# A change to a kernel

A Trainium2 kernel in raw Bass. Each change is traced through the code before it is run; then its result is given, and at the end why.

## The inputs

From the reference program:

~~~python
D_MODEL = 1024
BATCH = 1
SEQ = 256
DEPTH = 2
HEAD_DIM = 64
MIX_WIDTH = D_MODEL
GROUP_WIDTH = MIX_WIDTH // 2
N_HEADS = GROUP_WIDTH // HEAD_DIM
CONV_WIDTH = 31
MOBA_BLOCK = 256
MOBA_TOPK = 3
MOBA_Q_CHUNK = 32
NSA_KV_HEADS = 2
NSA_KV_WIDTH = NSA_KV_HEADS * HEAD_DIM
NSA_CMP_LEN = 32
NSA_CMP_STRIDE = 16
NSA_CMP_HIDDEN = 256
NSA_SEL_BLOCK = 64
NSA_TOPN = 16
NSA_WINDOW = 512
NSA_Q_CHUNK = 64
NSA_FORCE = 1e4
SWA_KV_HEADS = 2
SWA_KV_WIDTH = SWA_KV_HEADS * HEAD_DIM
SWA_WINDOW = 128
BAND_Q_BLOCK = 128
EPS = 1e-6
NEG = -1e30
TINY = 1e-30
EVEN_SIZES = (GROUP_WIDTH, GROUP_WIDTH, GROUP_WIDTH, GROUP_WIDTH, GROUP_WIDTH, GROUP_WIDTH, GROUP_WIDTH)
ODD_SIZES = (GROUP_WIDTH, NSA_KV_WIDTH, NSA_KV_WIDTH, NSA_KV_WIDTH, NSA_KV_WIDTH, NSA_KV_WIDTH,
             NSA_KV_WIDTH, 3 * N_HEADS, GROUP_WIDTH, GROUP_WIDTH, SWA_KV_WIDTH, SWA_KV_WIDTH, GROUP_WIDTH)
EVEN_IN = sum(EVEN_SIZES)
ODD_IN = sum(ODD_SIZES)
CHUNK = 64
MIX_WIDTH_2 = D_MODEL
D_FF = 2816
def setup_inputs(seed=0):
    out = dict(first_inputs(seed))
    for name, value in second_inputs(seed + 1).items():
        if name != "x":
            out[name + "_2"] = value
    return out
def setup_inputs(seed=0):
    import zlib
    import numpy as np
    out = dict(_drawn_inputs(seed))
    spreads = {}
    factors = {'norm_g': 2.797,
     'a_conv_b': 2.84,
     'a_ln_g': 5.279,
     'a_ln_b': 6.472,
     'b_qnorm_g': 8.0,
     'b_knorm_g': 8.0,
     'c_qnorm_g': 8.0,
     'c_knorm_cmp_g': 43.163,
     'c_knorm_slc_g': 8.0,
     'c_knorm_win_g': 8.0,
     'c_pos_k': 8.0,
     'c_pos_v': 43.056,
     'c_k_b1': 8.0,
     'c_k_b2': 35.782,
     'c_v_b1': 42.148,
     'c_v_b2': 25.993,
     'd_qnorm_g': 8.0,
     'd_knorm_g': 8.0,
     'd_sinks': 47.624,
     'a0_2': 20.44,
     'k_k_2': 200.0,
     'ln_x_b_2': 200.0,
     'ffn1_norm_2': 7.391,
     'mix_norm_2': 2.989,
     'w_lora_up_2': 8.0,
     'a_lora_up_2': 4.396,
     'k_a_2': 8.0,
     'r_k_2': 3.867,
     'ln_x_w_2': 45.834,
     'ffn2_norm_2': 7.537}
    for name, (base, spread) in spreads.items():
        noise = np.random.default_rng([zlib.crc32(name.encode()), seed]).standard_normal(out[name].shape)
        drawn = base * np.exp(spread * noise) if base else spread * noise
        out[name] = jnp.asarray(drawn.astype(out[name].dtype))
    for name, factor in factors.items():
        out[name] = (out[name] * factor).astype(out[name].dtype)
    return out
~~~

## The kernel

This version passes the check below. Parts that the changes do not touch are left out, as marked.

~~~python
from contextlib import ExitStack
import numpy as np
import concourse.bass as bass
from concourse import mybir
ALU = mybir.AluOpType
ACT = mybir.ActivationFunctionType
F32 = mybir.dt.float32
F32R = mybir.dt.float32r
AX_X = mybir.AxisListType.X
P = 128
T = 256
D = 1024
KT = D // P
NTT = T // P
DFF = 2816
FT = DFF // P
HD = 64
# ... lines 18 to 21 left out
CH = 64
NCH = T // CH
# ... lines 24 to 33 left out
class Columns:
    def __init__(self):
        self.at, self.n = {}, 0
    def add(self, name, width):
        self.at[name] = (self.n, width)
# ... lines 39 to 62 left out
    same = lambda s: (i // s) == (j // s)
# ... lines 64 to 71 left out
    row, col = i % CH, np.arange(CH)[None, :]
# ... lines 73 to 81 left out
    half = HD // 2
# ... lines 83 to 145 left out
    one = lambda a: cols_tile(a, slice(0, P))
# ... lines 147 to 171 left out
PLAN = [("even", 0), ("odd", 0)] + [(k, l) for l in range(2) for k in ("ffn1", "mix", "ffn2")]
# ... lines 173 to 204 left out
def norm_gains(x):
    of = {"even": "norm_g", "odd": "norm_g", "ffn1": "ffn1_norm_2", "mix": "mix_norm_2", "ffn2": "ffn2_norm_2"}
    rows = [x[of[kind]][1 if kind == "odd" else l] for kind, l in PLAN]
# ... lines 208 to 232 left out
def split_plan(kind):
    last = {}
    for n, (first, tiles, _) in enumerate(jobs_of(kind)):
        for t in range(first, first + tiles):
            last[t] = n
    tiles = sorted(last)
# ... lines 239 to 243 left out
SPLIT = {kind: split_plan(kind) for kind in ("even", "odd", "mix")}
# ... lines 245 to 263 left out
        self.order, self.first, self.last, self.tile = order, first, last, tile
# ... lines 265 to 275 left out
def build(nc, x_in, stream, params, csts, bias_in, lora_in, gains_in, taps_in, vb2, sinks, out):
    ctx = ExitStack()
    with ctx:
        def sb(name, *shape):
            return ctx.enter_context(nc.sbuf_tensor(name, [P, *shape], F32))
        def flat(ap):
            return ap.rearrange("p a b -> p (a b)")
        names = {}
        def sem(name):
            if name not in names:
                names[name] = ctx.enter_context(nc.semaphore(name))
            return names[name]
        PS = ctx.enter_context(nc.psum_tensor("PS", [P, 8, 512], F32))
# ... lines 289 to 292 left out
        YT = sb("yT", KT, T)
# ... lines 294 to 297 left out
        lora = sb("lora", 2 * 512)
# ... lines 299 to 304 left out
        def cst(name, lo=0, n=None):
            o, w = CST.at[name]
            return CSTt[:, o + lo:o + (w if n is None else lo + n)]
        ident = cst("ident")
# ... lines 309 to 336 left out
        def row_of(part, i):
            o = ROW_AT[i % len(ROW_AT)] + part * D
# ... lines 339 to 351 left out
        PT = lora[:, 0:2 * SPAN].rearrange("p (a b) -> p a b", a=2)
# ... lines 353 to 357 left out
        V = at(NTT, 512)
# ... lines 359 to 368 left out
        gates = at(NTT, 24)
# ... lines 370 to 385 left out
        Lab, LakT, LrbT, LrkT = (at(2, NH, CH) for _ in range(4))
        XI = at(2, NH, CH)
        YI = at(2, 4, P)
        GI = at(2, NH, CH // 2)
        RS = at(3, 2, P)
# ... lines 391 to 395 left out
        chunk_end = at(4, NCH)
# ... lines 397 to 399 left out
        wg = at(2, T)
        twd = at(T)
# ... lines 402 to 404 left out
        AW = at(NTT, NH, 2, HD)
        Kwtok = at(NTT, 256)
# ... lines 407 to 415 left out
        en = at(4, T)
        ep = at(4, T)
        qR, kR = at(2, T), at(2, T)
        Vret = at(NTT, 512)
# ... lines 420 to 422 left out
        by_token = lambda a: flat(a).rearrange("p (t n) -> p t n", t=NTT)
        Btok, Ktok, Vtok = by_token(kS), by_token(YT[:, 0:4, :]), by_token(kkr)
        qW, kW = aS[:, 0:2, :], aS[:, 2:4, :]
        STm = flat(kh).rearrange("p (e j c n) -> p e j c n", e=2, j=2, c=2)
        def place_of(j, e):
            return 4 * e + j
        def half(q):
            return slice(q * CH, (q + 1) * CH)
# ... lines 431 to 440 stand in the diff
            return ap.unsqueeze(2).broadcast_to([ap.shape[0], ap.shape[1], n])
        def rep(ap, n):
            return ap.unsqueeze(1).broadcast_to([ap.shape[0], n, ap.shape[1]])
        def banks(a, n=2):
            return PS[:, a:a + n, :].rearrange("p a b -> p (a b)")
        def chunks_of(a, g):
            return banks(a).rearrange("p (q m t) -> p m q t", q=2, t=CH)[:, 4 * g:4 * g + 4]
        def bank2(a, w):
# ... lines 449 to 458 left out
            def wait(self, n):
                self.eng.wait_ge(self.sem, n)
# ... lines 461 to 468 left out
        def _(sp):
            for t in range(NTT):
# ... lines 471 to 476 left out
            for n, (kind, l, tile0, jb0, f0, hn0) in enumerate(PHASES):
                if kind.startswith("ffn"):
                    turns_ = (FT if n + 1 < len(PHASES) else FT - SS) // SS
                    with sp.Fori(0, turns_) as it:
                        for c in range(SS):
                            for part in range(3):
                                t = tile0 + 3 * c + part
                                if part < 2:
                                    sp.wait_ge(sem("gu_lo"), it * (2 * SS) + (2 * (f0 + c) + part + 1))
# ... lines 486 to 508 left out
            for t in range(NTT):
                sp.wait_ge(sem("out_made"), t + 1)
                sp.dma_start(out[t * P:(t + 1) * P, :], xn[:, t, :]).then_inc(sem("out_stored"), 16)
            sp.wait_ge(sem("out_stored"), 16 * NTT)
# ... lines 513 to 517 left out
        def _(pool):
# ... lines 519 to 527 left out
            pool.wait_ge(sem("x_loaded"), 16 * NTT)
# ... lines 529 to 533 left out
            for n in range(1, len(PHASES) + 1):
                gain(n)
                for l in range(2):
                    m = [i for i, p in enumerate(PHASES) if p[:2] == ("mix", l)][0]
                    if n == arena_free(m):
# ... lines 539 to 541 left out
                        pool.dma_start(lora[:], lora_in[l]).then_inc(sem("lora_loaded"), 16)
        @block.tensor
        def _(pe):
# ... lines 545 to 604 left out
            def attention(kind, qs, ks, between, fill=lambda s: None):
                pairs = attention_pairs(kind)
                u0, p0, n = UNIT0[kind], PAIR0[kind], len(pairs)
                def scores(s):
# ... lines 609 to 611 left out
                    for span, tq, keys in ((slice(0, P), slice(0, P), slice(0, P)),
                                           (slice(P, SPAN), slice(P, T), slice(0, T))):
                        for e in range(2):
                            rows = slice(e * HD, (e + 1) * HD)
# ... lines 616 to 704 left out
            def odd_layer(tile0, jb0, hn0, n):
# ... lines 706 to 773 left out
                def compressed_turned():
                    pe.wait_ge(sem("pc_made"), 1)
                    for e in range(2):
                        for t in range(NTT):
                            ins = pe.transpose(PS[:, 3, (2 * e + t) * P:(2 * e + t + 1) * P],
                                               SC[:, e, t].rearrange("p a b -> p (a b)"), ident)
                    ins.then_inc(sem("pct_made"), 1)
                def between(s):
# ... lines 782 to 784 left out
                    elif s == 1:
                        pe.wait_ge(sem("kc_passed"), 1)
                        pe.matmul(PS[:, 2, 0:NCMP], cst("blk"), kcsq[:, 0:NCMP], start=True, stop=True)\
# ... lines 788 to 816 left out
                attention("odd", {"qc": Q1, "qd": Q2},
                          {"slc": lambda j, rows: KSW[rows, 0, :], "win": lambda j, rows: KSW[rows, 1, :],
                           "swa": lambda j, rows: KD[rows, :]}, between)
# ... lines 820 to 822 left out
            def ffn(tile0, f0, n):
                def gate_up(i):
                    s = i % SS
                    for part in range(2):
                        if i == 0:
                            pe.wait_ge(sem("gu_lo"), 2 * f0 + part + 1)
                        for k in range(KT):
                            if i == 0 and part == 0:
                                hT_ready(n, k)
                            u, b = 3 * s + part, 4 + 2 * s + part
                            pe.matmul(PS[:, b, :], Wh[:, u, k, :], HT2[:, k], start=(k == 0), stop=(k == KT - 1),
                                      skip_group_check=True)
                            ins = pe.matmul(PS[:, b, 0:T], Wl[:, u, k, :], Hh[:, k, :], start=False, stop=(k == KT - 1),
                                            skip_group_check=True)
                        ins.then_inc(sem(("gate_made", "gu_made")[part]), 1)
                def down(i, start, stop):
                    s = i % SS
                    w = [a[:, 3 * s + 2].rearrange("p a b -> p (a b)") for a in (Wh, Wl)]
                    for t in range(NTT):
                        for half in range(2):
                            cols = slice(half * 512, (half + 1) * 512)
# ... lines 844 to 869 left out
                down(FT - 1, False, True)
                pe.wait_ge(sem("acc_made"), 4 * n + 4)
                pe.sem_inc(sem("down_made"), 1)
            def mixer(l, tile0, jb0, n):
                J = lambda i: job("mix", tile0, jb0, i)
                J(0)
                J(1)
                J(2)
# ... lines 878 to 890 stand in the diff
                    ins = pe.matmul(PS[:, 4 + j // 2, (j % 2) * T:(j % 2 + 1) * T], lora[:, 512 + P * j:512 + P * (j + 1)],
                                    sgd[:, :], start=True, stop=True)
                ins.then_inc(sem("g_made"), 1)
                J(4)
                pe.wait_ge(sem("a_made"), l + 1)
                pe.wait_ge(sem("kksq_made"), l + 1)
                for j in range(2):
                    ins = pe.matmul(PS[:, 6 + j, :], cst("blk"), flat(kksq[:, 2 * j:2 * j + 2, :]),
# ... lines 899 to 903 left out
                pe.matmul(PS[:, 0, :], cst("swap"), flat(qR[:]), start=True, stop=True).then_inc(sem("rot_made"), 1)
                pe.matmul(PS[:, 3, :], cst("swap"), flat(kR[:]), start=True, stop=True).then_inc(sem("rot_made"), 1)
                J(10)
                def turned(i):
                    src, b = (em, csum, en, vS)[i], 4 + 2 * (i % 2)
                    if i >= 2:
                        pe.wait_ge(sem("tok_copied"), 4 * l + i - 1)
                    for c2 in range(NTT):
                        for j in range(4):
                            ins = pe.transpose(PS[:, b + c2, j * P:(j + 1) * P],
                                               src[:, j, c2 * P:(c2 + 1) * P], ident)
# ... lines 915 to 925 left out
                for c2 in range(NTT):
                    for j in range(2):
                        ins = pe.transpose(PS[:, 3, (2 * c2 + j) * P:(2 * c2 + j + 1) * P],
                                           kW[:, j, c2 * P:(c2 + 1) * P], ident)
                ins.then_inc(sem("kw_made"), 1)
                for j in range(2):
                    for c2 in range(NTT):
                        cc = slice(c2 * P, (c2 + 1) * P)
                        for e in range(2):
                            rows = slice(e * HD, (e + 1) * HD)
                            ins = pe.matmul(PS[:, 1 + e, (2 * j + c2) * P:(2 * j + c2 + 1) * P],
                                            kR[rows, j, cc], qR[rows, j, cc], start=True, stop=True)
                            if j == 1 and c2 == NTT - 1:
# ... lines 939 to 942 left out
                for c in range(3):
                    c2, q = c // 2, c % 2
                    rows = slice(q * CH, (q + 1) * CH)
                    for j in range(2):
                        for e in range(2):
                            ins = pe.matmul(PS[e * HD:(e + 1) * HD, 4 + c, j * P:(j + 1) * P],
                                            Kwtok[rows, c2, (2 * j + e) * HD:(2 * j + e + 1) * HD],
                                            Vret[rows, c2, (2 * e + j) * P:(2 * e + j + 1) * P],
                                            start=True, stop=True)
                    ins.then_inc(sem("kv_made"), 1)
                pe.wait_ge(sem("st_masked"), 2 * l + 2)
                pe.wait_ge(sem("rk_made"), l + 1)
                for j in range(2):
                    ins = pe.matmul(PS[:, 2 + j, :], cst("blk"), flat(sw[:, 2 * j:2 * j + 2, :]), start=True, stop=True)
# ... lines 957 to 975 stand in the diff
                    for i, (lhs, rhs) in enumerate(prods):
                        m = 5 * g + i
                        b = 4 + 2 * (m % 2)
                        if m >= 2:
                            pe.wait_ge(sem("l_masked"), 10 * l + m - 1)
                        for j in range(4):
                            o = j * CH
                            for q in range(2):
                                tokens = slice(g * P + q * CH, g * P + (q + 1) * CH)
                                for e in range(2):
                                    rows = slice(e * HD, (e + 1) * HD)
                                    ins = pe.matmul(PS[half(q), b + e, o:o + CH], lhs[rows, j, tokens],
                                                    rhs[rows, j, tokens], start=True, stop=True)
                        ins.then_inc(sem("l_made"), 1)
                    if g == 0:
                        pe.wait_ge(sem("bonus_made"), l + 1)
                        pe.wait_ge(sem("osq_made"), l + 1)
                        for e in range(2):
                            ins = pe.matmul(PS[:, 2 + e, :], cst("ones"), flat(Osq[:, 2 * e:2 * e + 2, :]),
# ... lines 995 to 997 left out
                for g in range(2):
                    pe.wait_ge(sem("l_masked"), 10 * l + 5 * g + 3)
                    for j in range(4):
                        for e in range(2):
                            h = 2 * j + e
                            for q in range(2):
                                ins = pe.matmul(PS[half(q), 2 + g, h * HD:(h + 1) * HD],
                                                LakT[half(q), g, place_of(j, e), :],
                                                Vtok[half(q), g, h * HD:(h + 1) * HD], start=True, stop=True)
                    ins.then_inc(sem("w1_made"), 1)
                pe.wait_ge(sem("l_masked"), 10 * l + 10)
                for s in range(INV_STEPS):
                    for g in range(2):
                        pe.wait_ge(sem("xi_made"), 2 * l * (INV_STEPS + 1) + 2 * s + g + 1)
                        later = later_columns(XI[:, g], 2 << s)
                        for j in range(4):
                            for e in range(2):
                                o = (2 * e + j // 2) * P
                                for q in range(2):
                                    ins = pe.matmul(PS[half(j % 2), 4 + 2 * g + q, o:o + CH // 2],
# ... lines 1018 to 1021 left out
                        for m in range(4):
                            ins = pe.transpose(PS[:, g, m * P:(m + 1) * P], pairs[:, m], ident)
                        ins.then_inc(sem("yi_made"), 1)
                    for g in range(2):
# ... lines 1026 to 1028 left out
                        for m in range(4):
                            for q in range(2):
                                for a in range(2):
                                    ins = pe.matmul(PS[half(q), 4 + 2 * g + a, m * P:m * P + CH // 2],
                                                    YI[half(a), g, m, q * CH:(q + 1) * CH],
                                                    GI[half(a), g, 4 * q + m, :], start=True, stop=True)
                        ins.then_inc(sem("xg_made"), 1)
                pe.wait_ge(sem("w1_copied"), 2 * l + 2)
                for g in range(2):
                    pe.wait_ge(sem("xi_made"), 2 * l * (INV_STEPS + 1) + 2 * INV_STEPS + g + 1)
                    for h in range(NH):
                        for q in range(2):
                            ins = pe.matmul(PS[half(q), 2 * g + h // 4, (h % 4) * P:(h % 4 + 1) * P],
# ... lines 1042 to 1067 stand in the diff
                def reads(g):
                    for j in range(4):
                        for q in range(2):
                            for e in range(2):
                                h, o = 2 * j + e, (4 * g + j) * CH
                                ins = pe.matmul(PS[half(e), q, o:o + CH], AU[g][half(q), 0, h * HD:(h + 1) * HD],
                                                LrbT[half(q), g, place_of(j, e), :], start=True, stop=True)
                    ins.then_inc(sem("rp_made"), 1)
                def local(g):
                    for j in range(4):
                        for part in range(2):
                            for q in range(2):
                                for e in range(2):
                                    h, o = 2 * j + e, (4 * g + j) * CH
                                    lhs = AU[g][half(q), 1] if part == 0 else Vtok[half(q), g]
                                    ins = pe.matmul(PS[half(e), 2 + q, o:o + CH], lhs[:, h * HD:(h + 1) * HD],
                                                    (LrbT, LrkT)[part][half(q), g, place_of(j, e), :],
# ... lines 1085 to 1112 stand in the diff
                    ins = pe.matmul(PS[:, 4 + j, :], cst("blk"), flat(Yl[:, 2 * j:2 * j + 2, :]), start=True, stop=True)
                ins.then_inc(sem("gn_sum"), 1)
                def y_wait(k):
                    if k == 5:
                        pe.wait_ge(sem("ysq_made"), l + 1)
                        for j in range(2):
                            ins = pe.matmul(PS[:, 6 + j, :], cst("blk"), flat(sw[:, 2 * j:2 * j + 2, :]),
                                            start=True, stop=True)
                        ins.then_inc(sem("gn_sum"), 1)
# ... lines 1122 to 1133 left out
        def _(act):
# ... lines 1135 to 1137 left out
            def rstd(n):
                act.preload_act_table_set("natural_log_exp_and_others")
                for t in range(NTT):
                    if n:
                        act.wait_ge(sem("x_made"), 4 * (n - 1) + 2 * t + 2)
                    elif t == 0:
                        act.wait_ge(sem("x_loaded"), 16 * NTT)
                    done.wait(done(act.activation(flat(HTt[:, 4 * t:4 * t + 4, :]), X[:, t, :], ACT.Square,
                                                  accum_out=stat[:, t:t + 1])))
                    done.wait(done(act.activation(stat[:, 2 + t:3 + t], stat[:, t:t + 1], ACT.Ln,
                                                  scale=1.0 / D, bias=cst("eps"))))
                    act.activation(stat[:, 4 + t:5 + t], stat[:, 2 + t:3 + t], ACT.Exp, scale=-0.5)\
                       .then_inc(sem("rstd_made"), 1)
            def hT_split(n):
                for i in range(4):
                    act.wait_ge(sem("xT_made"), 4 * n + i + 1)
                    half, cols = slice(4 * (i % 2), 4 * (i % 2) + 4), slice((i // 2) * P, (i // 2 + 1) * P)
# ... lines 1155 to 1157 left out
            def split_to(count):
                tiles, last, _ = SPLIT[now["kind"]]
                for q in range(now["done"], count):
                    tile = now["tile0"] + tiles[q]
                    act.wait_ge(*loaded(tile))
                    if q >= RING:
                        act.wait_ge(sem("job_made"), now["jb0"] + last[tiles[q - RING]] + 1)
# ... lines 1165 to 1195 left out
            def inv_root(dst, src, scale, bias=None, out_scale=None):
                done.wait(done(act.activation(dst, src, ACT.Ln, scale=scale, bias=cst("eps") if bias is None else bias)))
# ... lines 1198 to 1203 left out
            def attention(kind, hook):
                pairs = attention_pairs(kind)
                u0, n = UNIT0[kind], len(pairs)
                for s in range(n + 1):
                    if s < n:
# ... lines 1209 to 1212 left out
                        for e in range(2):
                            for t, span in enumerate((slice(0, P), slice(P, SPAN))):
# ... lines 1215 to 1403 left out
            def mixer(l, jb0, ph):
# ... lines 1405 to 1415 left out
                act.activation(sgd[:, :], wg[:, 1, :], ACT.Sigmoid).then_inc(sem("lora_in"), 1)
                raw_copy(1)
                raw_copy(2)
                act.wait_ge(sem("zw_made"), l + 1)
# ... lines 1420 to 1423 left out
                act.wait_ge(sem("za_made"), l + 1)
# ... lines 1425 to 1440 left out
                act.activation(flat(en), flat(csum), ACT.Exp, scale=KAPPA).then_inc(sem("decay_exp"), 1)
# ... lines 1442 to 1445 left out
                act.activation(flat(sw), flat(sw), ACT.Exp, scale=-0.5, bias=cst("kkb")).then_inc(sem("kkrs_made"), 1)
                act.activation(flat(kR), job_made(jb0, 8), ACT.Copy).then_inc(sem("job_out"), 1)
                for n in (9, 10):
                    act.activation(Vret[:, n - 9, :], job_made(jb0, n), ACT.Copy).then_inc(sem("job_out"), 1)
# ... lines 1450 to 1475 left out
                for e in range(2):
                    act.wait_ge(sem("oret_made"), 2 * l + e + 1)
# ... lines 1478 to 1509 left out
                inv_root(flat(aS), banks(6), 1.0 / HD, cst("lneps")).then_inc(sem("gn_rs_made"), 1)
# ... lines 1511 to 1534 left out
        def _(dve):
# ... lines 1536 to 1557 left out
            def split_to(count):
                tiles, last, _ = SPLIT[now["kind"]]
# ... lines 1560 to 1586 left out
            def add_to_x(n, factor):
                for t in range(NTT):
                    for half in range(2):
                        dve.wait_ge(sem("acc_made"), 4 * n + 2 * t + half + 1)
                        cols = slice(half * 512, (half + 1) * 512)
                        dve.scalar_tensor_tensor(X[:, t, cols], PS[:, 2 * t + half, :], factor, X[:, t, cols],
                                                 ALU.mult, ALU.add).then_inc(sem("x_made"), 1)
# ... lines 1594 to 1601 left out
            def attention(kind, pair_done, hook):
                pairs = attention_pairs(kind)
                u0, p0, n = UNIT0[kind], PAIR0[kind], len(pairs)
                for s in range(n + 3):
                    if s < n:
# ... lines 1607 to 1610 left out
                        dve.scalar_tensor_tensor(S[:, r], DIST[:, c.table], c.slope, PS[:, 4:6, 0:SPAN],
                                                 ALU.mult, ALU.add).then_inc(sem("s_biased"), 1)
# ... lines 1613 to 1622 left out
                    if 1 <= s <= n:
                        c, r = pairs[s - 1], (s - 1) % 3
                        dve.wait_ge(sem("exp_made"), u0 + s)
                        if c.table == 2:
                            done.wait(done(dve.tensor_tensor(den[:, r], den[:, r], sexp[:, r], ALU.add)))
# ... lines 1628 to 1642 left out
            def even_layer(jb0, hn0, ph):
                o = PAR.at["conv_w"][0]
                def gated(p):
# ... lines 1646 to 1649 left out
                    for c in (2 * p, 2 * p + 1):
                        dve.tensor_scalar(conv[:, c, :], hpad[:, c, 0:T], par("conv_w", c, 1), par("conv_b", c, 1),
                                          ALU.mult, ALU.add).then_inc(sem(f"conv_step{p}"), 1)
                def taps(p, a, b):
                    with dve.Fori(a, b) as k:
                        for c in (2 * p, 2 * p + 1):
                            dve.wait_ge(sem(f"conv_step{p}"), k * 2 + (c % 2 - 1))
                            dve.scalar_tensor_tensor(conv[:, c, :], hpad[:, c, bass.ds(k, T)],
                                                     PARt[:, bass.ds(k * 4 + (o + c), 1)], conv[:, c, :],
                                                     ALU.mult, ALU.add).then_inc(sem(f"conv_step{p}"), 1)
# ... lines 1660 to 1679 left out
                def hook(s):
                    if s < 4:
                        taps(1, second + 2 * s, second + 2 * s + 2)
                    elif s == 5:
# ... lines 1684 to 1686 left out
                        dve.tensor_tensor(flat(conv), banks(2), flat(conv), ALU.add).then_inc(sem("conv_whole"), 1)
# ... lines 1688 to 1704 left out
                dve.tensor_tensor(conv, conv, rep(lnrs, 4), ALU.mult).then_inc(sem("conv_normed"), 1)
# ... lines 1706 to 1713 left out
            def odd_layer(jb0, hn0, ph):
# ... lines 1715 to 1734 left out
                done.wait(done(dve.tensor_scalar(gates, gates, 1.0, None, ALU.add)))
                done.wait(done(dve.reciprocal(gates, gates)))
                sc = SC.rearrange("p e t j n -> p (e t j) n")[:, :, 0:NCMP]
                def hook(s):
                    if s == 0:
                        dve.wait_ge(sem("vc_made"), 1)
                        done.wait(done(dve.tensor_scalar(kcb[:, 0:NCMP], PS[:, 2, 0:NCMP], par("k_b2"), None, ALU.add)))
# ... lines 1742 to 1744 left out
                        for j in range(4):
                            rows = slice(32 * j, 32 * j + 32)
# ... lines 1747 to 1760 left out
                    elif s == 4:
# ... lines 1762 to 1770 left out
                        dve.tensor_tensor(sc, sc, bc(smax, NCMP), ALU.subtract).then_inc(sem("sc_passed"), 1)
                    elif s == 5:
# ... lines 1773 to 1780 left out
                        done.wait(done(dve.tensor_reduce(ssum, sc, AX_X, ALU.add)))
# ... lines 1782 to 1787 left out
                        dve.tensor_tensor(sc, sc, bc(srec, NCMP), ALU.mult).then_inc(sem("pc_made"), 1)
# ... lines 1789 to 1813 left out
            def split_gu(tile0, f0, i, it=None, parts=(0, 1)):
                for part in parts:
                    dve.wait_ge(sem("gu_hi"), turns(it, 2 * FLOOP, 2 * (f0 + i) + part + 1))
# ... lines 1817 to 1852 left out
            def mixer(l, jb0, ph):
# ... lines 1854 to 1891 left out
                done.wait(done(dve.scalar_tensor_tensor(flat(kh), flat(kh), 1.0, flat(kS), ALU.add, ALU.mult)))
# ... lines 1893 to 1902 left out
                dve.tensor_tensor(flat(csum), flat(csum), flat(en), ALU.mult)
                dve.scalar_tensor_tensor(flat(em), flat(kkr), -1.0, flat(em), ALU.mult, ALU.mult)
                k = done(dve.tensor_tensor(flat(en), flat(en), flat(kh), ALU.mult))
                done.wait(k)
                done.wait(done(dve.tensor_copy(chunk_end, ep.rearrange("p j (c t) -> p j c t", c=NCH)[:, :, :, CH - 1])))
                dve.tensor_tensor(flat(ep), flat(ep), flat(rS), ALU.mult).then_inc(sem("tilde_made"), 1)
                for i, (a, s_) in enumerate(((qW, "sinq"), (kW, "sink"))):
                    dve.wait_ge(sem("rot_made"), 2 * l + i + 1)
                    dve.tensor_tensor(a, PS[:, 3 * i, :].rearrange("p (j t) -> p j t", j=2),
                                      rep(cst(s_), 2), ALU.mult).then_inc(sem("rot_read"), 1)
# ... lines 1913 to 1915 left out
                for a, c_ in ((qR, "cosq"), (kR, "cosk")):
                    k = done(dve.tensor_tensor(a, a, rep(cst(c_), 2), ALU.mult))
                done.wait(k)
                dve.wait_ge(sem("rot_read"), 2 * l + 2)
                for a, turned in ((qR, qW), (kR, kW)):
                    k = done(dve.tensor_tensor(a, a, turned, ALU.add))
                done.wait(k)
                dve.tensor_tensor(flat(qW), flat(qR), cst("QW"), ALU.mult)
                dve.tensor_tensor(flat(kW), flat(kR), cst("KW"), ALU.mult).then_inc(sem("ret_qk_made"), 1)
                dm = cst("DM").rearrange("p (e j n) -> p e j n", e=2, j=2)
                for e in range(2):
                    dve.wait_ge(sem("st_made"), 2 * l + e + 1)
                    for j in range(2):
                        ins = dve.tensor_tensor(STm[:, e, j], PS[:, 1 + e, 256 * j:256 * j + 256]
                                                .rearrange("p (c n) -> p c n", c=2), rep(dm[:, e, j, :], 2), ALU.mult)
                    ins.then_inc(sem("st_masked"), 1)
                for c in range(3):
                    dve.wait_ge(sem("kv_made"), 3 * l + c + 1)
                    kv = PS[:, 4 + c, 0:256].rearrange("p (j n) -> p j n", j=2)
                    if c == 0:
                        dve.tensor_copy(RS[:, 0], kv).then_inc(sem("rstate_made"), 1)
                    else:
                        dve.wait_ge(sem("rstate_made"), 3 * l + c)
                        for j in range(2):
                            ins = dve.scalar_tensor_tensor(RS[:, c, j, :], RS[:, c - 1, j, :], cst("g64", j, 1),
                                                           kv[:, j, :], ALU.mult, ALU.add)
# ... lines 1942 to 1946 left out
                for g in range(2):
                    for i, (dst, mask) in enumerate(dsts):
# ... lines 1949 to 1952 left out
                        dve.tensor_tensor(d, PS[:, b:b + 2, 0:4 * CH].rearrange("p e (j n) -> p e j n", j=4),
                                          rep(cst(mask), 4).unsqueeze(1).broadcast_to([P, 2, 4, CH]), ALU.mult)\
                           .then_inc(sem("l_masked"), 1)
                for g in range(2):
                    dve.wait_ge(sem("l_masked"), 10 * l + 5 * g + 1)
                    dve.tensor_tensor(XI[:, g], XI[:, g], rep(cst("I64"), NH), ALU.add).then_inc(sem("xi_made"), 1)
                gated = []
                def retention(part):
                    heads = slice(2 * (part % 2), 2 * (part % 2) + 2)
                    if part < 2:
# ... lines 1963 to 1966 left out
                    else:
                        done.wait(gated[part - 2])
# ... lines 1969 to 1972 left out
                def output_factors(j):
                    dve.wait_ge(sem("bonus_made"), l + 1)
                    dve.wait_ge(sem("g_copied"), l + 1)
                    dve.scalar_tensor_tensor(vS[:, j, :], vS[:, j, :], p_("ln_b", j), gS[:, j, :], ALU.add, ALU.mult)
                    return done(dve.tensor_scalar(gS[:, j, :], gS[:, j, :], p_("ln_w", j), None, ALU.mult))
                for s in range(INV_STEPS):
                    for g in range(2):
# ... lines 1980 to 1982 left out
                        dve.tensor_tensor(GI[:, g], bank2(4 + 2 * g, P)[:, :, 0:CH // 2], rep(cst(f"M{4 << s}"), NH),
                                          ALU.mult).then_inc(sem("gi_masked"), 1)
                    if s < 4:
                        factors_made = output_factors(s)
                    for g in range(2):
                        dve.wait_ge(sem("xg_made"), 2 * (INV_STEPS * l + s) + g + 1)
                        later = later_columns(XI[:, g], 2 << s).rearrange("p (s a) b i -> p s a b i", a=2)
                        more = banks(4 + 2 * g).rearrange("p (a s n) -> p s a n", a=2, n=P)[:, :, :, 0:CH // 2]                            .rearrange("p s a (b i) -> p s a b i", i=2 << s)
                        dve.tensor_tensor(later, later, more, ALU.add).then_inc(sem("xi_made"), 1)
                for g in range(2):
                    dve.wait_ge(sem("au_made"), 2 * l + g + 1)
# ... lines 1994 to 2026 stand in the diff
                row_lo(ph, 0)
                y_lo(ph, 0)
                y_lo(ph, 1)
                row_lo(ph, 1)
                dve.wait_ge(sem("yl_copied"), 2 * l + 2)
                dve.wait_ge(sem("ys_made"), l + 1)
                for jj in range(2):
                    ys = PS[:, jj, :].rearrange("p (j t) -> p j t", j=2)[:, :, CH:T]
                    yl = Yl[:, 2 * jj:2 * jj + 2, CH:T]
                    ins = dve.tensor_tensor(yl, yl, ys, ALU.add)
# ... lines 2037 to 2039 left out
                dve.scalar_tensor_tensor(flat(Yl), banks(4), -1.0 / HD, flat(Yl), ALU.mult, ALU.add)\
# ... lines 2041 to 2044 left out
                for h in range(2):
                    hh = slice(2 * h, 2 * h + 2)
# ... lines 2047 to 2049 left out
                    dve.tensor_tensor(flat(YT[:, hh, :]), y, flat(vS[:, hh, :]), ALU.add)\
# ... lines 2051 to 2071 left out
            for t in range(NTT):
# ... lines 2073 to 2091 left out
~~~

## The check

Each version is built for the chip and then run in the instruction-level simulator with its race detector on. The run must end, and the outputs must be finite and agree with the reference within bounds. A version can fail by a data race, a semaphore race, a deadlock, NaN or inf, wrong values, a read of memory that it has not written, or a refusal by the build. The simulator fills memory that was never written with NaN and refuses most reads of bytes that still belong to an earlier tile.

## Change 1, to the kernel above

~~~diff
--- before.py
+++ after.py
@@ -431,10 +431,9 @@
         def later_columns(a, s):
             return a.rearrange("p m (b two i) -> p m b two i", two=2, i=s)[:, :, :, 1, :]
         AU = [flat(a).rearrange("p (a n) -> p a n", a=2) for a in (em, csum)]
-        Mt = flat(en).rearrange("p (c j n) -> p c j n", c=2, n=P)
+        Mt = flat(en)[:, 0:2 * 4 * HD].rearrange("p (c j n) -> p c j n", c=2, n=HD)
         aw = AW.rearrange("p a b c d -> p (a b c d)")
-        Sst3 = aw[:, 0:3 * 4 * P].rearrange("p (c j n) -> p c j n", c=3, j=4)
-        EM = aw[:, 3 * 4 * P:4 * 4 * P].rearrange("p (j n) -> p j n", j=4)
+        Sst3 = aw[:, 0:3 * 4 * HD].rearrange("p (c j n) -> p c j n", c=3, j=4)
         RpT = rS
         Yl = kh
         def bc(ap, n):
@@ -878,13 +877,12 @@
                 pe.wait_ge(sem("lora_loaded"), 16 * (l + 1))
                 pe.wait_ge(sem("lora_in"), l + 1)
                 for j in range(4):
-                    ins = pe.matmul(PS[:, 4 + j // 2, (j % 2) * T:(j % 2 + 1) * T], lora[0:HD, P * j:P * (j + 1)],
-                                    twd[0:HD, :], start=True, stop=True)
-                ins.then_inc(sem("zw_made"), 1)
-                for j in range(4):
-                    ins = pe.matmul(PS[:, 6 + j // 2, (j % 2) * T:(j % 2 + 1) * T], lora[HD:P, P * j:P * (j + 1)],
-                                    wg[HD:P, 0, :], start=True, stop=True)
-                ins.then_inc(sem("za_made"), 1)
+                    zw = pe.matmul(PS[:, 4 + j // 2, (j % 2) * T:(j % 2 + 1) * T], lora[0:HD, P * j:P * (j + 1)],
+                                   twd[0:HD, :], start=True, stop=True)
+                    za = pe.matmul(PS[:, 6 + j // 2, (j % 2) * T:(j % 2 + 1) * T], lora[HD:P, P * j:P * (j + 1)],
+                                   wg[HD:P, 0, :], start=True, stop=True)
+                zw.then_inc(sem("zw_made"), 1)
+                za.then_inc(sem("za_made"), 1)
                 J(3)
                 pe.wait_ge(sem("sw_made"), l + 1)
                 for j in range(4):
@@ -957,19 +955,19 @@
                 ins.then_inc(sem("rks_made"), 1)
                 pe.wait_ge(sem("job_out"), jb0 + 13)
                 pe.wait_ge(sem("rstate_made"), 3 * l + 3)
-                for e in range(2):
-                    rows = slice(e * HD, (e + 1) * HD)
-                    for j in range(2):
-                        for c2 in range(NTT):
-                            o = PS[:, e, j * T + c2 * P:j * T + (c2 + 1) * P]
-                            pe.matmul(o, Vret[:, c2, (2 * e + j) * P:(2 * e + j + 1) * P], STm[:, e, j, c2, :],
+                for j in range(2):
+                    for c2 in range(NTT):
+                        for e in range(2):
+                            pe.matmul(PS[:, e, j * T + c2 * P:j * T + (c2 + 1) * P],
+                                      Vret[:, c2, (2 * e + j) * P:(2 * e + j + 1) * P], STm[:, e, j, c2, :],
                                       start=True, stop=False)
-                            for q in range(2):
-                                c = 2 * c2 + q
-                                if c:
-                                    ins = pe.matmul(o[:, q * CH:(q + 1) * CH], RS[rows, c - 1, j, :],
-                                                    qW[rows, j, c * CH:(c + 1) * CH], start=False, stop=(q == 1))
-                    ins.then_inc(sem("oret_made"), 1)
+                        for c in range(max(2 * c2, 1), 2 * c2 + 2):
+                            for e in range(2):
+                                rows = slice(e * HD, (e + 1) * HD)
+                                ins = pe.matmul(PS[:, e, j * T + c * CH:j * T + (c + 1) * CH], RS[rows, c - 1, j, :],
+                                                qW[rows, j, c * CH:(c + 1) * CH], start=False, stop=(c % 2 == 1))
+                                if (j, c) == (1, 3):
+                                    ins.then_inc(sem("oret_made"), 1)
                 prods = ((csum, em), (em, csum), (en, em), (csum, ep), (en, ep))
                 for g in range(2):
                     cc = slice(g * P, (g + 1) * P)
@@ -1042,26 +1040,36 @@
                                             XI[half(q), g, place_of(h // 2, h % 2), :],
                                             AW[half(q), g, h].rearrange("p a b -> p (a b)"), start=True, stop=True)
                     ins.then_inc(sem("au_made"), 1)
-                def own(c, b, last):
-                    g, q = c // 2, c % 2
+                def own(chunks):
                     for j in range(4):
-                        o = PS[:, b, j * P:(j + 1) * P]
-                        pe.matmul(o, Btok[half(q), g, j * P:(j + 1) * P], AU[g][half(q), 1, j * P:(j + 1) * P],
-                                  start=(j == 0), stop=False, skip_group_check=True)
-                        ins = pe.matmul(o, Ktok[half(q), g, j * P:(j + 1) * P], Vtok[half(q), g, j * P:(j + 1) * P],
-                                        start=False, stop=last, skip_group_check=True)
-                    return ins
+                        for part in range(2):
+                            for c, b, last in chunks:
+                                g, q = c // 2, c % 2
+                                for e in range(2):
+                                    h = slice((2 * j + e) * HD, (2 * j + e + 1) * HD)
+                                    lhs = (Btok, Ktok)[part][half(q), g, h]
+                                    rhs = (AU[g][half(q), 1, h], Vtok[half(q), g, h])[part]
+                                    ins = pe.matmul(PS[half(e), b, j * HD:(j + 1) * HD], lhs, rhs,
+                                                    start=(j == 0 and part == 0), stop=(last and part == 1),
+                                                    skip_group_check=True)
+                                if last and part == 1 and j == 3:
+                                    ins.then_inc(sem("state_sum"), 1)
                 def carried(c, b):
                     for j in range(4):
-                        ins = pe.matmul(PS[:, b, j * P:(j + 1) * P], Mt[:, c - 1, j, :], Sst3[:, c - 1, j, :],
-                                        start=False, stop=True, skip_group_check=True)
-                    return ins
-                def transition(c):
-                    g, q = c // 2, c % 2
+                        for e in range(2):
+                            ins = pe.matmul(PS[half(e), b, j * HD:(j + 1) * HD], Mt[half(e), c - 1, j, :],
+                                            Sst3[half(e), c - 1, j, :], start=False, stop=True, skip_group_check=True)
+                    ins.then_inc(sem("state_sum"), 1)
+                def transitions():
                     for j in range(4):
-                        ins = pe.matmul(PS[:, 3 + c, j * P:(j + 1) * P], AU[g][half(q), 0, j * P:(j + 1) * P],
-                                        Btok[half(q), g, j * P:(j + 1) * P], start=True, stop=True)
-                    ins.then_inc(sem("m_made"), 1)
+                        for c in (1, 2):
+                            g, q = c // 2, c % 2
+                            for e in range(2):
+                                h = slice((2 * j + e) * HD, (2 * j + e + 1) * HD)
+                                ins = pe.matmul(PS[half(e), 3 + c, j * HD:(j + 1) * HD], AU[g][half(q), 0, h],
+                                                Btok[half(q), g, h], start=True, stop=True)
+                            if j == 3:
+                                ins.then_inc(sem("m_made"), 1)
                 def au_ready(g):
                     pe.wait_ge(sem("au_copied_act"), 2 * l + g + 1)
                     pe.wait_ge(sem("au_copied_dve"), 2 * l + g + 1)
@@ -1085,28 +1093,28 @@
                                                     start=(part == 0), stop=(part == 1))
                     ins.then_inc(sem("yl_made"), 1)
                 au_ready(0)
-                own(0, 6, True).then_inc(sem("state_sum"), 1)
-                transition(1)
-                own(1, 7, False)
+                own([(0, 6, True), (1, 7, False)])
                 au_ready(1)
-                transition(2)
+                transitions()
                 reads(0)
-                pe.wait_ge(sem("m_masked"), 2 * l + 1)
+                pe.wait_ge(sem("m_summed"), 2 * l + 1)
                 pe.wait_ge(sem("state_made"), 3 * l + 1)
-                carried(1, 7).then_inc(sem("state_sum"), 1)
-                own(2, 4, False)
+                carried(1, 7)
+                own([(2, 4, False)])
                 reads(1)
-                pe.wait_ge(sem("m_masked"), 2 * l + 2)
+                pe.wait_ge(sem("m_summed"), 2 * l + 2)
                 pe.wait_ge(sem("state_made"), 3 * l + 2)
-                carried(2, 4).then_inc(sem("state_sum"), 1)
+                carried(2, 4)
                 local(0)
                 local(1)
                 pe.wait_ge(sem("rp_added"), 2 * l + 2)
                 pe.wait_ge(sem("state_made"), 3 * l + 3)
                 for j in range(4):
                     for c in range(1, 4):
-                        ins = pe.matmul(PS[:, j // 2, (j % 2) * T + c * CH:(j % 2) * T + (c + 1) * CH],
-                                        Sst3[:, c - 1, j, :], RpT[:, j, c * CH:(c + 1) * CH], start=True, stop=True)
+                        for e in range(2):
+                            ins = pe.matmul(PS[half(e), j // 2, (j % 2) * T + c * CH:(j % 2) * T + (c + 1) * CH],
+                                            Sst3[half(e), c - 1, j, :], RpT[half(e), j, c * CH:(c + 1) * CH],
+                                            start=True, stop=True)
                 ins.then_inc(sem("ys_made"), 1)
                 pe.wait_ge(sem("y_sum_made"), l + 1)
                 for j in range(2):
@@ -1994,33 +2002,24 @@
                     dve.tensor_copy(AU[g][:, :, 4 * HD:].rearrange("p a (h n) -> p a h n", n=HD),
                                     PS[:, 2 * g + 1, :].rearrange("p (h a n) -> p a h n", a=2, n=HD))\
                        .then_inc(sem("au_copied_dve"), 1)
-                def decay_made(c):
-                    return done(dve.tensor_tensor(EM, rep(cst("BD"), 4), bc(chunk_end[:, :, c], P), ALU.mult))
-                def transition_masked(c):
+                def transition_made(c):
                     dve.wait_ge(sem("m_made"), 2 * l + c)
-                    mt = Mt[:, c - 1]
-                    done.wait(done(dve.tensor_tensor(mt, PS[:, 3 + c, :].rearrange("p (j n) -> p j n", j=4),
-                                                     rep(cst("BD"), 4), ALU.mult)))
-                    dve.tensor_tensor(mt, mt, rep(ident, 4), ALU.add).then_inc(sem("m_masked"), 1)
+                    dve.tensor_tensor(Mt[:, c - 1], PS[:, 3 + c, 0:4 * HD].rearrange("p (j n) -> p j n", j=4),
+                                      rep(cst("I64"), 4), ALU.add).then_inc(sem("m_summed"), 1)
                 def state(c):
                     dve.wait_ge(sem("state_sum"), 3 * l + c + 1)
-                    dve.tensor_tensor(Sst3[:, c], PS[:, (6, 7, 4)[c], :].rearrange("p (j n) -> p j n", j=4),
-                                      EM, ALU.mult).then_inc(sem("state_made"), 1)
+                    dve.tensor_tensor(Sst3[:, c], PS[:, (6, 7, 4)[c], 0:4 * HD].rearrange("p (j n) -> p j n", j=4),
+                                      bc(chunk_end[:, :, c], HD), ALU.mult).then_inc(sem("state_made"), 1)
                 def reads_added(g):
                     dve.wait_ge(sem("rp_made"), 2 * l + 2)
                     cc = slice(g * P, (g + 1) * P)
                     dve.tensor_tensor(RpT[:, :, cc].rearrange("p j (q t) -> p j q t", q=2), chunks_of(0, g),
                                       ep[:, :, cc].rearrange("p j (q t) -> p j q t", q=2), ALU.add)\
                        .then_inc(sem("rp_added"), 1)
-                done.wait(decay_made(0))
                 state(0)
-                transition_masked(1)
-                dve.wait_ge(sem("state_made"), 3 * l + 1)
-                done.wait(decay_made(1))
-                transition_masked(2)
+                transition_made(1)
+                transition_made(2)
                 state(1)
-                dve.wait_ge(sem("state_made"), 3 * l + 2)
-                done.wait(decay_made(2))
                 for g in range(2):
                     reads_added(g)
                 state(2)
~~~

### Trace

1. The diff, hunk by hunk.
 - Views: `Mt` becomes the first 512 columns of `en`, shaped [P,2,4,64]. `Sst3` becomes `aw[:, 0:768]`, shaped [P,3,4,64]. `EM` goes.
 - Lora matmuls: zw (banks 4, 5) and za (banks 6, 7) are interleaved; `zw_made` and `za_made` are kept.
 - Retention output: the loop order becomes j, c2, e over banks 0 and 1, with `oret_made`.
 - `own`, `carried` and `transitions` work on 64x64 head blocks in banks 6, 7, 4 and 4, 5, with `state_sum` and `m_made`.
 - Call sequence: `m_masked` becomes `m_summed`; the `ys` matmuls are split by e.
 - DVE: `decay_made` and the BD mask go, as do two self-waits on `state_made`; `transition_made` adds `I64`.

2. Views. `en` is at(4, T), so it has 1024 columns and 0:512 fits (c stride 256, j stride 64). `AW` has 2·8·2·64 = 2048 columns, so 0:768 fits. `Sst3` overlays AW for g=0, which the `au_made` matmuls read. Can `state(0)` overwrite it too early? It waits for `state_sum` 3l+1, which `own` raises after both g of the au loop on PE. The Trainium skill (tensor engine page) says matmuls start and complete in program order, so those reads are over. `Mt` overlays `en`, which `prods` and `turned` read; its write waits for `m_made`, also later on PE. Closed.

3. Lora. j=0: zw bank 4 columns 0:256, za bank 6. j=3: zw bank 5, za bank 7. zw uses rows 0:64 and za rows 64:128, so different row tiles may run together, always in different banks. `zw.then_inc` sits on zw of j=3, with one za matmul still to come into bank 7, while ACT may read banks 4 and 5: no shared bank. Both were behind the same `lora_in` and `lora_loaded` waits before. `ins` is assigned again in the `sgd` loop before its use. Each semaphore still rises once per layer.

4. Retention. For j=0, c2=0: full matmuls start columns 0:128 in banks 0 and 1; then c runs over range(1,2), so c=1 adds columns 64:128 from `RS[rows, 0]`. For j=1, c2=1: starts at 384:512, then c=2 adds 384:448 and c=3 adds 448:512. The old column was j·T+c2·P+q·CH, which equals j·T+c·CH. Does the interleave break accumulation? A start clears bits only in its own bank; each bank sees the same sequence as before, including the stop flags (c=1 and c=3). The row-tile-0 product goes to bank 0 and the row-tile-1 product to bank 1, so neighbouring tiles never share a bank. `(j, c) == (1, 3)` holds for e=0 and e=1: two increments, as ACT's `2 * l + e + 1` needs. At the first, bank 0 is finished and PE only writes bank 1. Closed.

5. `own([(0, 6, True), (1, 7, False)])`. j=0, part 0: chunk 0 has g=0, q=0, so rows 0:64 go to bank 6, partitions 0:64 then 64:128, both with start. Chunk 1 has q=1, rows 64:128, bank 7, both with start. Would the e=1 start wipe e=0's bits? The Trainium skill (PSUM page) puts the zero region at the bank times the written 32-partition quadrants; e=0 owns quadrants 0 and 1, e=1 owns 2 and 3. So each is cleared once. j=1, part 0 has no start: its columns 64:128 have clear bits and are overwritten; part 1 adds. j=3 ends at column 256. A bank carries one row tile here, and the two row tiles use separate banks.

6. Increments in `own`. The `if` stands after the e loop, inside the chunk loop: for chunk 0 at part 1, j=3 it fires once, on e=1, the last write to bank 6. Chunk 1 never fires. The total is 1 from `own`, 1 from `carried(1,7)` and 1 from `carried(2,4)`: 3 per layer, matching `3 * l + c + 1`. DVE's read of bank 6 meets only PE writes to banks 7, 4, 5, 0 and 1.

7. `transitions`. c=1: g=0, q=1, bank 4; c=2: g=1, q=0, bank 5. Both au copies are awaited by `au_ready(0)` and `au_ready(1)`. Row tiles alternate between separate banks. `m_made` reaches 2l+1 at c=1, j=3 and 2l+2 at c=2. The repeated start=True clears bits only, and nothing accumulates there. Are banks 4 and 5 still being read? The au loop waited for the final `xi_made`, which DVE raises on its reads of banks 4 to 7.

8. Bank 4 reuse. `own([(2, 4, False)])` follows the wait on `m_summed` 2l+1, and that increment is on the instruction that reads bank 4. Bank 5 is covered by 2l+2 before `gn_sum` writes it. Bank 4's first matmuls for both e have start, so old bits vanish.

9. `carried(1, 7)`. K rows and output partitions are both half(e). Could row tiles 0 and 1 in one bank collide? The skill's PSUM page measures the error for different row tiles in one bank × quadrant. These outputs are in quadrants 0–1 and 2–3, the same shape as the au matmuls `PS[half(q), ...]` from `XI[half(q), ...]`. Against `own`'s row tile 1 in bank 7: the wait for `state_made` and `m_summed` lies between, and `m_made` comes after `own`'s matmuls on PE, so they are complete. For bank 4, chunk 2's `own` uses row tile 0 and `carried` e=1 writes 64:128 from row tile 1; `reads(1)` and a wait for `state_made` 3l+2 stand between. That count can be met early, since it needs only `carried(1)`. Is an overlap then possible? `reads(1)` puts 16 matmuls into banks 0 and 1 between the two, and its q=1 matmuls use row tile 1 while q=0 use row tile 0, so each tile's own queue has other work first. The skill does not give an exact bound. The old code left the same interval between the half(q) `own` and a full-array `carried`. The risk is small.

10. Arithmetic. For head 2j+e the old diagonal block was rows e·64.., columns j·128+e·64..; the new one is rows e·64.., columns j·64... Old off-diagonal blocks were zeroed by BD. Old Mt = BD-masked product + `ident`; the diagonal block of ident is a 64x64 identity in each half. `I64` is added to `XI` on both token halves of 64 partitions, consistent with a per-half identity, though its definition is left out. `bc(chunk_end[:, :, c], HD)` gives [P,4,64], the old decay on the block. `chunk_end` was completed under `done.wait`. The bias of the state by Mt uses K = half(e), which drops only zeros.

11. `ys`: `Sst3[half(e), c-1, j]` with `RpT[half(e), j]` gives value rows of head 2j+e in half(e); the other half contributed zeros. Every partition of columns 64:256 of each j is written. Row tile e stays in its own quadrants. `rp_added` 2l+2 and `state_made` 3l+3 precede it.

12. DVE order: `state(0)`, `transition_made(1)`, `transition_made(2)`, `state(1)`, reads, `state(2)`. PE gives `state_sum` 1, `m_made` 1 and 2, `rp_made` 1, then waits for `m_summed` 1 and `state_made` 1, both available; `carried(1)` releases `state(1)`. `rp_made` 2 precedes PE's wait for `state_made` 2, and `state(1)` does not need it. `reads_added` then runs and `carried(2)` releases `state(2)`. There is no cycle. The removed `state_made` self-waits guarded only rewriting `EM`, which is gone; the three `Sst3` slices are disjoint. Reads of 0:256 of each bank touch written columns only.

13. Weighing. No fault was found. The riskiest new access is the half-height `carried` accumulation into banks 7 and 4 from two row tiles; disjoint quadrants, plus the start on `(j == 0 and part == 0)` for each e, close it. Residual doubt is in the unseen `I64` definition and any unseen use of `m_masked`. The forecast is a pass.

Verdict before the run: it passes the check (chance of passing: 88 in 100).

### Result

The version failed with a data race.

~~~text
PsumBankConflict: PSUM bank conflict (core 0): PE WRITE(PS) and the earlier PE WRITE(PS) both use PSUM bank 4, partitions 64-95, and nothing orders them: the earlier instruction is PE instruction #4227 and engine PE is only synchronized with PE instructions through #4211. PSUM collision: two Tensor Engine matmuls from different row tiles (stationary operands at SBUF partitions 0 and 64, tiling mode 64x64) write the same PSUM bank quadrant (partitions 64-127 and 64-127) without ordering. The PE array runs different row tiles of one tiling mode concurrently; on trn2 this is NRT error 1004 (PSUM_COLLISION) at 4 or more fp32 columns per matmul and silently wrong sums at 1-2 columns.
Prior Instruction I-4504 :  PE Matmult out=[dt.float32@PS_set+264384:[[4096, 64], [1, 64]]] in=[dt.float32@arena_set+27092:[[35100, 64], [1, 64]], dt.float32@yT_set+960:[[2048, 64], [1, 64]]] start_tensor_calc=False stop_tensor_calc=False tile_size=(64, 64) tile_position=(0, 64) 
Current Instruction I-4524 :  PE Matmult out=[dt.float32@PS_set+264192:[[4096, 64], [1, 64]]] in=[dt.float32@arena_set+2264080:[[35100, 64], [1, 64]], dt.float32@arena_set+2275860:[[35100, 64], [1, 64]]] start_tensor_calc=False stop_tensor_calc=True tile_size=(64, 64) tile_position=(64, 64) 
~~~

## Trying a fix

Step 9 already found this hazard and left it as a small risk. The prior write is `own` chunk 2 at j=3, row tile 0 into bank 4, partitions 64-127; the current one is `carried(2, 4)` with e=1, row tile 64. The 16 matmuls of `reads(1)` order nothing: `state_made` 3l+2 reaches only #4211, before #4227. PE needs a wait on a completion after `own`.

~~~diff
--- before.py
+++ after.py
@@ -1105,4 +1105,5 @@
                 pe.wait_ge(sem("m_summed"), 2 * l + 2)
                 pe.wait_ge(sem("state_made"), 3 * l + 2)
+                pe.wait_ge(sem("rp_made"), 2 * l + 2)
                 carried(2, 4)
                 local(0)
~~~

The second `rp_made` of the layer sits on the last matmul of `reads(1)`, after `own` on PE, and matmuls complete in order, so the wait covers #4227. It adds no increment and cannot deadlock, since PE issues that matmul first. `carried(1, 7)` is already covered through `m_made` and `m_summed`, and `ys` through `rp_added`. The remaining risk is a fault in `local`, `ys` or the values, which the run had not reached. Chance of passing: 88 in 100.

The patched version passed the check.

The run confirms that a wait on the second `rp_made` orders `own` before `carried(2, 4)`, and no further fault showed; the patched version was not run on a chip. It is a real cure: completion of `reads(1)` implies completion of `own`. It orders slightly more than needed, giving up the overlap of the tail of `reads(1)` with `carried(2, 4)`. The change is otherwise kept whole, and the printed code shows no second place to mend.

## Why change 1 failed

The rule, from the message and the Trainium skill's PSUM page: two writes from different row tiles of one tiling mode must be ordered by software before they share a bank quadrant. Before the change, `carried` read all 128 rows of `Mt[:, c - 1, j, :]`, so it was no second row tile beside the 64-row `own`. A true overlap would harm a chip (error 1004), but 17 matmuls lie between, and whether the two still overlap there was not run.

The trace in hindsight. Step 9 found the pair, noted that `state_made` 3l+2 "needs only `carried(1)`", then let it go because `reads(1)` has 16 matmuls and "each tile's own queue has other work first". Intervening matmuls are not a wait, and the PSUM page leaves synchronization of row tiles to software.

Its comparison with the old code states a true interval but proves nothing here, since a full-array `carried` is not the case that the message names.

The likeness to the au matmuls misled too: there each row tile keeps its own quadrants, whereas `own` for chunk 2 writes `PS[half(e), ...]` for both e from rows 0:64. Step 13's "disjoint quadrants" therefore fails for `own` against `carried`. Listing what each wait before `carried(2, 4)` proves complete would have shown the gap that the patched version fills.

To carry over. Where matmuls use row tiles, as after a full-height one is split, list for each PSUM bank and quadrant every earlier write from another row tile of the same tiling mode, and require an explicit drain of PE between the two or a wait that traces back to an increment on that write or on a later PE matmul; matmuls in between do not count as order.
